# A change to a kernel

A Trainium2 kernel in raw Bass. Each change is traced through the code before it is run; then its result is given, and at the end why.

## The inputs

From the reference program:

~~~python
D_MODEL = 2048
BATCH = 1
SEQ = 256
DEPTH = 1
LRU_WIDTH = D_MODEL
LRU_HEADS = 16
LRU_HEAD_DIM = LRU_WIDTH // LRU_HEADS
CONV_W = 4
LRU_C = 8.0
HEAD_DIM = 128
N_Q_HEADS = 16
N_KV_HEADS = 4
GQA_GROUP = N_Q_HEADS // N_KV_HEADS
WINDOW = 128
ATTN_WIDTH = N_Q_HEADS * HEAD_DIM
KV_WIDTH = N_KV_HEADS * HEAD_DIM
N_BRANCHES = 2
C_IN = 2 * LRU_WIDTH + ATTN_WIDTH + 2 * KV_WIDTH + N_BRANCHES * D_MODEL
SPLITS = tuple(np.cumsum([LRU_WIDTH, LRU_WIDTH, ATTN_WIDTH, KV_WIDTH, KV_WIDTH]).tolist())
FFN_HIDDEN = int(math.ceil(8 * D_MODEL / 3 / 256) * 256)
N_MOD = 6
EPS = 1e-6
HYENA_WIDTH = 1024
CONV_WIDTH = 3
FILTER_EMB_DIM = 33
FILTER_HIDDEN = 64
DECAY_TARGET = 1e-2
FAST_DECAY_PCT = 0.3
SLOW_DECAY_PCT = 1.5
DECAY_SHIFT = 0.05
N_HEADS = 8
QK_NOPE_DIM = 128
QK_ROPE_DIM = 64
V_HEAD_DIM = 128
Q_LORA_RANK = 512
KV_LORA_RANK = 256
ROPE_THETA = 10000.0
Q_BLOCK = 128
ATTN_WIDTH_2 = N_HEADS * V_HEAD_DIM
MIX_WIDTH = HYENA_WIDTH + ATTN_WIDTH_2
D_FF = 5632
def setup_inputs(seed=0):
    out = dict(first_inputs(seed))
    for name, value in second_inputs(seed + 1).items():
        if name != "x":
            out[name + "_2"] = value
    return out
def setup_inputs(seed=0):
    import zlib
    import numpy as np
    out = dict(_drawn_inputs(seed))
    spreads = {}
    factors = {'norm1_g': 3.307,
     'b_in': 3.093,
     'conv_b': 3.752,
     'lru_ba': 8.0,
     'lru_bx': 8.0,
     'sinks': 6.008,
     'norm2_g': 3.456,
     'q_norm_gain_2': 7.015,
     'ffn_conv_b_2': 5.156,
     'filt_b1_2': 2.819}
    for name, (base, spread) in spreads.items():
        noise = np.random.default_rng([zlib.crc32(name.encode()), seed]).standard_normal(out[name].shape)
        drawn = base * np.exp(spread * noise) if base else spread * noise
        out[name] = __import__('jax').numpy.asarray(drawn.astype(out[name].dtype))
    for name, factor in factors.items():
        out[name] = (out[name] * factor).astype(out[name].dtype)
    return out
~~~

## The kernel

This version passes the check below. Parts that the changes do not touch are left out, as marked.

~~~python
from collections import defaultdict
from contextlib import ExitStack
import numpy as np
import concourse.bass as bass
import concourse.mybir as mybir
F32 = mybir.dt.float32
F32R = mybir.dt.float32r
ALU = mybir.AluOpType
ACT = mybir.ActivationFunctionType
AX = mybir.AxisListType
P = 128
S = 256
# ... lines 13 to 25 left out
PV = {}
_n = 0
for _name, _w in [("norm1_g", 16), ("b_in", 88), ("conv_w", 64), ("conv_b", 16), ("lru_ba", 16), ("lru_bx", 16),
                  ("lru_lambda", 16), ("norm2_g", 16), ("c", 16), ("ada_b", 96), ("sinks", 16),
                  ("pre_mix_gain_2", 16), ("hyena_conv_w_2", 72), ("hyena_conv_b_2", 24), ("hyena_bias_2", 8),
# ... lines 31 to 35 left out
class Signal:
    def __init__(self, sem, by=1):
        self.sem, self.by, self.n, self.after = sem, by, 0, {}
    def __call__(self, *names):
        self.n += self.by
        for name in names:
            self.after[name] = self.n
        return self.sem, self.by
    def __getitem__(self, name):
        return self.sem, self.after.get(name, 0)
    def last(self):
        return self.sem, self.n
# ... lines 48 to 53 left out
class Waits:
    def __init__(self, e):
        self.e, self.seen = e, {}
    def wait_ge(self, sem, v):
        if v > self.seen.get(id(sem), 0):
            self.e.wait_ge(sem, v)
            self.seen[id(sem)] = v
# ... lines 61 to 69 left out
class Background:
# ... lines 71 to 74 left out
    def step(self):
        self.steps += 1
        if self.first:
            if next(self.first[0], "end") == "end":
                self.first.pop(0)
            return
        for x in self.second[:self.width]:
            if self.steps - x[1] >= SPACE[self.width]:
                x[1] = self.steps
                if next(x[0], "end") == "end":
# ... lines 85 to 89 left out
class Soon:
# ... lines 91 to 94 left out
    def step(self):
        self.left[:] = [g for g in self.left if next(g, "end") != "end"]
# ... lines 97 to 157 left out
def gemm_order():
# ... lines 159 to 174 left out
    g += [(("x0", j), 16) for j in range(8)] + [(("mx", n), 16) for n in range(4)]
# ... lines 176 to 184 left out
def width(key):
    return MOVING.get(key[0], P)
# ... lines 187 to 195 left out
    banks, before, half, half_before, holder, n, m, halves_of = {}, {}, {}, {}, [None] * 4, 0, 0, [None] * 2
# ... lines 197 to 237 left out
    slot, before, last, n, u = {}, {}, [None] * USLOTS, 0, 0
# ... lines 239 to 266 left out
def ramp_steps():
    out, begun, ready = [], 0, 0
    for j in range(KT):
        row = []
        while ready < min(j + 4, KT):
            if begun < KT:
                row.append(("begin", begun))
                begun += 1
            if begun > ready + 1 or begun == KT:
                row.append(("end", ready))
                ready += 1
        out.append(row)
# ... lines 279 to 283 left out
def _program(nc, d, out, ctx):
# ... lines 285 to 292 left out
    def signal(name, by=1):
        s = Signal(ctx.enter_context(nc.semaphore("s_" + name)), by)
# ... lines 295 to 318 left out
    PVT = sb("PVT", [P, NPV])
# ... lines 320 to 324 left out
    AUX = sb("AUX", [P, 4 * S])
    SQ = [AUX[:, S * i:S * (i + 1)] for i in range(2)]
    SA, INV = AUX[:, 2 * S:3 * S], AUX[:, 3 * S:4 * S]
# ... lines 328 to 339 left out
    def pv(name, j=0, n=1):
        return PVT[:, PV[name] + j:PV[name] + j + n]
# ... lines 342 to 398 left out
    UT, X0 = G1[:, 0:8, :], G1[:, 8:16, :]
# ... lines 400 to 404 left out
    CI = [G3[:, 2048 + 264 * i:2048 + 264 * i + 258] for i in range(3)]
# ... lines 406 to 437 left out
    loaded = {k: signal("load_" + k, 16) for k in ("pv", "z", "w3", "cs", "win", "id", "x", "lw", "mask", "row1", "row2",
# ... lines 439 to 464 left out
    fn = signal("act_func")
# ... lines 466 to 472 left out
    sv = signal("dve_small")
# ... lines 474 to 478 left out
    ev = signal("dve_gemm")
    cv = signal("dve_conv")
# ... lines 481 to 493 left out
    def freed(key, tb):
        if key in GROUPS[0]:
            return [eu[key]]
        if key[0] == "mx":
            return [ev[key] if tb else ev["mx half", key[1]], sqr["m", tb, key[1]]]
        if key[0] in ("wo", "fd"):
            return [rs[key, tb]]
        if key[0] in ("ml", "lo", "ma", "ao"):
            return [(ev if key[0] in ("ml", "ma") else el)[key, tb]]
        if key[0] in ("fg", "fu"):
            return [(fn if key[0] == "fg" else el)["f", key[1], tb]]
        return [(ea if key[0] in ("cq", "ck", "vn") else ev)[key]]
    def sync(e):
        w = Waits(e)
        e.dma_start(PVT[:, :], d["pv"]).then_inc(*loaded["pv"]("pv"))
# ... lines 509 to 527 left out
    def pool(e):
# ... lines 529 to 544 left out
        for n in range(6):
            if n >= 2:
                w.wait_ge(*ev[("ml", n - 2), 1])
            e.dma_start(MIXROW[:, n % 2, :], d["mixrow"][n]).then_inc(*loaded[f"mix{n % 2}"](n))
        def gate_row(g, row, name):
# ... lines 550 to 552 left out
            e.dma_start(row, gate_dram[g].to_broadcast([P, DM])).then_inc(*loaded[name](name))
        w.wait_ge(*pvp["a", 15])
        gate_row("g1", ROW1, "row1")
        for n in (6, 7):
            w.wait_ge(*ev[("ma", n - 6), 1])
# ... lines 558 to 573 left out
        w.wait_ge(*ev[("mx", 3)])
# ... lines 575 to 580 left out
    def tensor(e):
# ... lines 582 to 595 left out
        def columns(n, last=False):
# ... lines 597 to 726 left out
        def group(keys, X, name, turn_half, make, row):
# ... lines 728 to 763 left out
            for kt, key, whi, wlo, names in sorted(tiles((KT - 2, KT - 1)), key=lambda x: keys.index(x[1])):
                w.wait_ge(*xl[name, kt])
                last = kt == KT - 1
                if key == keys[1] and not last:
                    row()
# ... lines 769 to 806 left out
        def filters():
            for n in range(4):
# ... lines 809 to 811 left out
                w.wait_ge(*sv["fz"])
# ... lines 813 to 833 left out
        def sum_of(name, acc, n):
# ... lines 835 to 837 left out
            w.wait_ge(*sv["one"])
# ... lines 839 to 841 left out
        def warm(n):
            w.wait_ge(*sv["one"])
# ... lines 844 to 854 left out
        for kind in FRONT:
            next(xt if kind == "x" else flt)
        for kind in LATER:
            next(xt if kind == "x" else flt)
        first_tiles(0, NU * KT)
        assert next(flt, None) is None and next(xt, None) is None
        misc = Ring(MB, BANK)
        misc.until = [(eu, ("u", 2 * i + 1)) for i in range(4, 8)]
        def lru():
            for t in range(STEPS):
                for h in range(16):
                    if t == GATED[h] - 1:
# ... lines 867 to 869 left out
                        w.wait_ge(*cv["u", h])
# ... lines 871 to 874 left out
        def v_turn(g):
            b, old = misc.take(("v", g), cp, ("v", g))
            w.wait_ge(*old)
            w.wait_ge(*ev["kv", 4 + g])
# ... lines 879 to 885 left out
        def head(h):
# ... lines 887 to 889 left out
            w.wait_ge(*ev["q", h])
            w.wait_ge(*ev["kv", g])
# ... lines 892 to 987 left out
        def row_of(name, signal=cp, until=None):
            b, old = misc.take(("row", name), signal, until or ("row", name))
# ... lines 990 to 994 left out
            m.then_inc(*summed(("row", name)))
# ... lines 996 to 1028 left out
        def head2(h):
            b, old = misc.take(("score2", h), exa, ("b", h))
            w.wait_ge(*old)
            w.wait_ge(*ev["qn", h])
            w.wait_ge(*ev["kn", h])
# ... lines 1034 to 1120 left out
        spec = spectrum()
        for j in range(8):
# ... lines 1123 to 1125 left out
            gemm(("x0", j), XA, ALLK)
            if j == 0:
                u_turn(7)
            next(spec, None)
            for i in INVERSE.get(j, []):
# ... lines 1131 to 1154 left out
    def scalar(e):
# ... lines 1156 to 1188 left out
        def half(key, bias=None, scale=None):
            kw = {} if bias is None else {"bias": bias}
            kw |= {} if scale is None else {"scale": scale}
            w.wait_ge(*mm[key])
            if HALF_BEFORE[key]:
                w.wait_ge(*ev[HALF_BEFORE[key]])
            e.activation(half_of(key), bank_of(key)[:, S:2 * S], ACT.Identity, **kw).then_inc(*eh(key))
        def square(name, i, acc, src, scale=None):
            kw = {} if scale is None else {"scale": scale}
# ... lines 1198 to 1203 left out
        def sum_root(name, o, n):
            w.wait_ge(*summed[name])
            w.wait_ge(*sv["eps"])
            e.activation(o, BANK["sum", name][:, 0:2], ACT.Sqrt, scale=1.0 / n, bias=EPSC).then_inc(*rt(name))
# ... lines 1208 to 1210 left out
        def root(name, n, tb=None):
            w.wait_ge(*(sqr[name, 1, 0] if PARTS[name] == 1 else sqa[event_of(name, tb)]))
            w.wait_ge(*sv["eps"])
            e.activation(rooted(name, tb), total(name, tb), ACT.Sqrt, scale=1.0 / n, bias=EPSC).then_inc(
# ... lines 1215 to 1217 left out
        def gained(X, kt, name, turns, j, i, gain):
            w.wait_ge(*turned[turns, j])
            e.activation(X[kt][:, 0:S], BANK[turns, j][:, i * S:(i + 1) * S], ACT.Identity,
                         scale=gain).then_inc(*xh((name, kt)))
        w.wait_ge(*loaded["pv"]["pv"])
        e.activation(SM[:, 0:16], pv("c", 0, 16), ACT.Silu).then_inc(*sl("c"))
# ... lines 1224 to 1226 left out
        e.activation(lp[0], pv("lru_lambda", 0, 16), ACT.Abs).then_inc(*sl("abs"))
        w.wait_ge(*sl["abs"])
        e.activation(lp[1], lp[0], ACT.Exp, scale=-1.0).then_inc(*sl("exp"))
# ... lines 1230 to 1233 left out
        w.wait_ge(*sv["fz"])
        e.activation(fs[:, 3, :], fs[:, 1, :], ACT.Identity, scale=pv("filt", 4)).then_inc(*sl("minus"))
# ... lines 1236 to 1244 left out
        def x_turns():
# ... lines 1246 to 1251 left out
            for n in range(2):
                for tb in range(2):
                    c = slice(1024 * n, 1024 * (n + 1))
                    e.activation(XS[:, tb, c], RES[:, tb, c], ACT.Copy, scale=inverse_of("x", tb)).then_inc(
# ... lines 1256 to 1262 left out
        def h_made(i):
            w.wait_ge(*sv["sc1", i])
            w.wait_ge(*cp["x", i // 2])
            e.activation(xt_[i], xt_[i], ACT.Identity, scale=SC[:, i:i + 1], bias=MOD[:, 2 * i:2 * i + 1]).then_inc(*hx(i))
# ... lines 1267 to 1270 left out
        next(xt)
        for kind in FRONT:
            next(xt if kind == "x" else flt)
        for kind in LATER:
            next(xt if kind == "x" else flt)
# ... lines 1276 to 1281 left out
        assert next(flt, None) is None and next(xt, None) is None
# ... lines 1283 to 1285 left out
        for o in range(NU):
# ... lines 1287 to 1290 left out
            e.activation(UP[o][:, 3:3 + S], bank_of(("u", o))[:, o % 2 * S:(o % 2 + 1) * S], ACT.Identity,
                         bias=pv("b_in", o)).then_inc(*eu(("u", o)))
        def modulated(what, i):
            if what == "begin":
# ... lines 1295 to 1297 left out
                kw = {"scale": SC[:, i:i + 1], "bias": MOD[:, 48 + i:49 + i]}
                e.activation(XA[i][:, 0:S], src, ACT.Identity, **kw).then_inc(*xh(("h2", i)))
                w.wait_ge(*xl["h2", i - 4])
                e.activation(TEMP["h2", i], src, ACT.Identity, **kw).then_inc(*ta(("h2", i)))
        def lru():
            for t in range(STEPS):
                for h in range(16):
                    if t == GATED[h]:
# ... lines 1306 to 1310 left out
                        e.activation(R4[:, c], BANK["lru", h][:, 0:S], ACT.Sigmoid, bias=pv("lru_ba", h))
                        e.activation(I4[:, c], BANK["lru", h][:, S:2 * S], ACT.Sigmoid,
                                     bias=pv("lru_bx", h)).then_inc(*lra(("gate", h)))
                for q in range(4):
                    R4, T4, A4 = LS[:, 2 * (q % 2), :], LS[:, 4, :], LS[:, 5, :]
                    if t == LAST[q] + 1:
                        w.wait_ge(*lra["gate", 4 * q + 3])
                        w.wait_ge(*sv["sp"])
                        if q >= 1:
                            w.wait_ge(*lrv["scan", 4 * q - 1])
                        for j in range(4):
                            h, c = 4 * q + j, slice(j * S, (j + 1) * S)
                            i = e.activation(T4[:, c], R4[:, c], ACT.Tanh, scale=SP[:, h:h + 1])
                        i.then_inc(*lra(("tanh", q)))
                    if t == LAST[q] + 3:
                        for j in range(4):
                            h, c = 4 * q + j, slice(j * S, (j + 1) * S)
                            i = e.activation(A4[:, c], R4[:, c], ACT.Exp, scale=SN[:, h:h + 1])
# ... lines 1329 to 1344 left out
        for o in range(8):
            units(("kv", o))
            half(("kv", o), bias=pv("b_in", 48 + o))
            if o >= 5:
                v_turn(o - 5)
        def head(h):
# ... lines 1351 to 1353 left out
            e.activation(p[:, 0:P], p[:, 0:P], ACT.Exp, bias=x[:, 0:1], accum_out=x[:, 2:3])
            e.activation(p[:, P:P + S], p[:, P:P + S], ACT.Exp, bias=x[:, 1:2], accum_out=x[:, 3:4])
            e.activation(x[:, 4:6], x[:, 0:2], ACT.Exp, bias=pv("sinks", h)).then_inc(*exa(("a", h)))
# ... lines 1357 to 1366 left out
        for o in range(16):
            units(("q", o))
            half(("q", o), bias=pv("b_in", 32 + o))
# ... lines 1370 to 1374 left out
        for o in range(16):
            units(("gt", o))
            half(("gt", o), bias=pv("b_in", 16 + o))
            t = TEMP["gt", o]
            w.wait_ge(*ev["gt", o])
            e.activation(t, t, ACT.Gelu_apprx_tanh).then_inc(*fn(("gt", o)))
            soon.add(split(XB, o, t, "yl", el, ("gt", o)))
        def gate(key, n, o):
            for tb in range(2):
                w.wait_ge(*ev[key, tb])
                e.activation(o[:, tb, :], o[:, tb, :], ACT.Sigmoid).then_inc(*fn((key, tb)))
# ... lines 1386 to 1390 left out
        def gate_turned(g):
            w.wait_ge(*ev["gt", 15])
# ... lines 1393 to 1414 left out
        def later_square(name, i, acc, src, signal, event, scale=None):
            w.wait_ge(*signal[event])
            square(name, i, acc, src, scale)
# ... lines 1418 to 1434 left out
        def h2_half(tb, kts):
# ... lines 1436 to 1439 left out
            w.wait_ge(*sv["sc2"])
            for i in kts:
                w.wait_ge(*turned["h2", i // 2, tb])
                src, c = BANK["h2", i // 2, tb][:, i % 2 * P:(i % 2 + 1) * P], slice(tb * P, (tb + 1) * P)
                kw = {"scale": SC[:, i:i + 1], "bias": MOD[:, 48 + i:49 + i]}
                e.activation(XA[i][:, c], src, ACT.Identity, **kw).then_inc(*xh(("h2", i, tb)))
                if tb:
                    continue
                e.activation(TEMP["h2", i][:, c], src, ACT.Identity, **kw).then_inc(*ta(("h2", i, tb)))
# ... lines 1449 to 1467 left out
        def first_out(n):
# ... lines 1469 to 1475 left out
            for j in (2 * n, 2 * n + 1):
                for i in range(2):
                    gained(XA, 2 * j + i, "xn", "xn", j, i, pv("pre_mix_gain_2", 2 * j + i))
                yield
        def first_roots():
            for _ in range(3):
                yield
            w.wait_ge(*sv["t2g"])
# ... lines 1484 to 1493 left out
        for ci, ch in enumerate(CHUNKS):
            for c in HIDDEN[ci]:
# ... lines 1496 to 1501 left out
                for tb in range(2):
                    e.activation(FH[:, tb, :], bank_of(("fg", c), tb), ACT.Silu).then_inc(*fn(("f", c, tb)))
# ... lines 1504 to 1515 left out
        def by_tokens(key, o, name):
# ... lines 1517 to 1520 left out
            for tb in range(2):
                e.activation(o[:, tb, :], bank_of(key, tb)[:, 0:width(key)], ACT.Identity,
                             scale=inverse_of("g", tb)).then_inc(*ea(*([key, (key, tb)] if tb else [(key, tb)])))
# ... lines 1524 to 1536 left out
        def row_of(name, o):
            w.wait_ge(*summed["row", name])
            copy(o, BANK["row", name][:, 0:S]).then_inc(*cp(("row", name)))
        def c_gained(j):
            w.wait_ge(*mm[("fd", 2, 3)])
            for i in range(2):
                k = 2 * j + i
                gained(XB, k, "c", "c", j, i, pv("q_norm_gain_2", k) if j < 2 else pv("kv_norm_gain_2", i))
# ... lines 1545 to 1550 left out
            w.wait_ge(*md[11])
            for tb in range(2):
                copy(vt2[:, tb, chunk(n)], bank_of(("vn", n), tb)).then_inc(
                    *ea(*([("vn", n)] if tb else [("vn half", n)])))
        def head2(h):
            p, x, b = PB2[h % 3], ST2[h % 3], BANK["score2", h]
            yield
            w.wait_ge(*at_["max2", h])
            w.wait_ge(*mm[("qp", 0)])
            if h >= 3:
                w.wait_ge(*ptp["b", h - 3])
                w.wait_ge(*oc["b", h - 3])
            for qb in range(2):
                c = slice(qb * S, (qb + 1) * S)
                t = e.activation(p[:, c], b[:, c], ACT.Exp, bias=x[:, qb:qb + 1], scale=SC2,
                                 accum_out=x[:, 2 + qb:3 + qb])
            t.then_inc(*exa(("b", h)))
            yield
            yield
            w.wait_ge(*ptp["b", h])
            if h >= 3:
                w.wait_ge(*pvp["b", h - 3])
            copy(PT2[h % 3], BANK["p2", h]).then_inc(*ptc(("b", h)))
            yield
            w.wait_ge(*pvp["b", h])
            w.wait_ge(*at_["inv2", h])
            for qb in range(2):
                c = slice(qb * P, (qb + 1) * P)
                t = e.activation(QN[:, h, c], BANK["o2", h][:, c], ACT.Identity, scale=x[:, 4 + qb:5 + qb])
            t.then_inc(*oc(("b", h)))
        units(("h1", 0))
        w.wait_ge(*stored["g2"])
        half(("h1", 0))
        row_of("t2", INV[:, :])
        c_gained(2)
        units(("h2", 0))
        half(("h2", 0))
        c_gained(0)
        c_gained(1)
        units(("h1", 1))
        half(("h1", 1))
        u_turn(0)
        units(("h2", 1))
        half(("h2", 1))
        bg.width = 3
        for n in range(2):
            units(("vn", n))
            v_out(n)
        for h in range(8):
            half(("kn", h))
            if h % 4 == 1:
                units(("kn", h - 1))
        for h in range(8):
            units(("qn", h))
            half(("qn", h))
        units(("qp", 0))
        for j in range(2, 8):
            units(("h1", j))
            half(("h1", j))
            if j == 2:
                for i in range(2):
                    w.wait_ge(*turned["qp", i])
                    copy(QP[:, 2 * i:2 * i + 2, :].rearrange("p a n -> p (a n)"), BANK["qp", i]).then_inc(*cp(("qp", i)))
                for h in range(8):
                    bg.later(head2(h))
            u_turn(j - 1)
            units(("h2", j))
            half(("h2", j))
        bg.drain()
        def spectrum():
            w.wait_ge(*pvp["b", 7])
            for ch in range(2):
                for a in range(2):
                    w.wait_ge(*ufp[ch, a, 0])
                    copy(UF[:, a, 0, chunk(ch)], BANK["uf", ch, a, 0]).then_inc(*ufa((ch, a)))
                yield
                yield
        spec = spectrum()
        for j in range(7):
            if j == 4:
# ... lines 1631 to 1636 stand in the diff
                w.wait_ge(*pvp["b", 7])
                for tb in range(2):
                    token_square("o", tb, j, QN[:, 4 * j:4 * j + 4, tb * P:(tb + 1) * P],
                                 ACC[:, 0, 512:1024].rearrange("p (h n) -> p h n", h=4))
            next(spec, None)
            for i in INVERSE.get(j, []):
                w.wait_ge(*hv["yx", i])
                square("y", i, SA[:, :], UT[:, i, :])
        def attended(*kts):
            for i in kts:
                gained(XA, i, "mx", "y2", i // 2, i % 2, pv("attn_out_gain_2", i))
        u = BEGIN["mx", 0]
        boundary(BEGIN["x0", 7][0])
        w.wait_ge(*mm[("x0", 7)])
        attended(0, 1, 2, 3)
        half(("x0", 7))
        boundary(BEGIN["x0", 7][1])
        assert next(spec, None) is None
        attended(4, 5)
        boundary(u[0])
        attended(6, 7)
        boundary(u[1])
        w.wait_ge(*hv["yx", 7])
        square("y", 7, SA[:, :], UT[:, 7, :])
        boundary(u[2])
        sum_root("y", YROOT, 1024)
        for p in range(4):
            for i in (8 + 2 * p, 9 + 2 * p):
                scaled(XA, i, "mx", i)
            boundary(u[3 + p])
        boundary(u[7])
        for n in range(3):
            if n:
                units(("mx", n))
            w.wait_ge(*mm[("mx", n)])
            w.wait_ge(*hv["uf", 1, 1])
            for tb in range(2):
                token_square("m", tb, n, bank_of(("mx", n), tb), JUNK3)
        root_table()
        def hn_half(tb, kts):
            for i in kts:
                w.wait_ge(*turned["hn", i // 2, tb])
                e.activation(XA[i][:, tb * P:(tb + 1) * P], BANK["hn", i // 2, tb][:, i % 2 * P:(i % 2 + 1) * P],
                             ACT.Identity, scale=pv("pre_ffn_gain_2", i)).then_inc(*xh(("hn", i, tb)))
        def mixed_squares(n):
            for tb in range(2):
                token_square("h", tb, n, RES[:, tb, chunk(n)], JUNK3)
        def mixed(what, i):
            if what == "begin":
                gained(XA, i, "hn", "hn", i // 2, i % 2, pv("pre_ffn_gain_2", i))
                if i % 4 == 3:
                    mixed_squares(i // 4)
            elif i == 15:
                root("h", DM)
        key = ("mx", 3)
        rest = BEGIN[key][-3:]
        units(key, False, slice(-3))
        w.wait_ge(*mm[key, "half"])
        token_square("m", 0, 3, bank_of(key, 0), JUNK3)
        root("m", DM, 0)
        boundary(rest[0])
        boundary(rest[1])
        hn_half(0, range(EARLY))
        w.wait_ge(*mm[key])
        token_square("m", 1, 3, bank_of(key, 1), JUNK3)
        root("m", DM, 1)
        boundary(rest[2])
        hn_half(1, range(EARLY))
        mixed_squares(0)
        group(GROUPS[-1], mixed, EARLY)
        row_of("h", INV2)
        for ci, ch in enumerate(CHUNKS):
            for j, hh in enumerate(ch):
                if hh == 1:
                    boundary(BEGIN["gg", 2][0])
                units(("gg", hh), part=slice(hh == 2, None))
                half(("gg", hh))
                units(("gu", hh), part=slice(0, 1))
                t = CO2[hh % 2]
                w.wait_ge(*cv["gg", hh])
                e.activation(t, t, ACT.Gelu_apprx_tanh).then_inc(*fn(("gg", hh)))
# ... lines 1718 to 1721 left out
            for n in range(4):
                key = ("gd", ci, n)
                if key in BY_HALF:
                    root_table()
                    units(key, True, slice(-3))
                    w.wait_ge(*ev["gd half", n])
# ... lines 1728 to 1731 left out
                    w.wait_ge(*ev[key])
# ... lines 1733 to 1736 left out
                if ci == 2:
                    for tb in range(2):
                        w.wait_ge(*ev["gd", 2, n] if tb else ev["gd half", n])
                        token_square("e", tb, n, FT[:, tb, chunk(n)], JUNK3)
        assert fed[0] == NUNITS
    def vector(e):
# ... lines 1743 to 1746 left out
        convs = [0]
        def tt(o, a, b, op):
            return e.tensor_tensor(o, a, b, op)
        def stt(o, a, s, b, op0, op1):
            return e.scalar_tensor_tensor(out=o, in0=a, scalar=s, in1=b, op0=op0, op1=op1)
# ... lines 1752 to 1781 left out
        def mod_sum(s):
# ... lines 1783 to 1787 left out
            tt(MOD[:, c], MOD[:, c], pv("ada_b", 8 * s, 8), ALU.add).then_inc(*md(s))
        def boundary(u):
            bg.step()
            for s in ADA_SUM.get(u, ()):
# ... lines 1792 to 1810 left out
        def out_of(key, o, scale=None):
            w.wait_ge(*eh[key])
            b, t = bank_of(key), half_of(key)
            if scale is None:
                return tt(o, b[:, 0:S], t, ALU.add).then_inc(*ev(key))
            return stt(o, b[:, 0:S], scale, t, ALU.mult, ALU.add).then_inc(*ev(key))
# ... lines 1817 to 1831 left out
        def diagonal(name, stat, inverse):
            t, old = temps.take(("diagonal", name), summed, ("row", name))
# ... lines 1834 to 1838 left out
        def low(X, kt, name, turns, j, i, gain):
            w.wait_ge(*xh[name, kt | 1])
            stt(X[kt][:, S:2 * S], BANK[turns, j][:, i * S:(i + 1) * S], gain, X[kt][:, 0:S].bitcast(F32),
                ALU.mult, ALU.subtract).then_inc(*xl((name, kt)))
        e.memset(ONE[:, :], 1.0).then_inc(*sv("one"))
        e.memset(EPSC, EPS).then_inc(*sv("eps"))
        def chain(ins):
            ins.then_inc(*sv())
            w.wait_ge(*sv.last())
        def filter_arg(i):
            k = 2 * i
            r = slice(0, P if i else 64)
            freq, bias = (PVT[r, PV["filt"] + x:PV["filt"] + x + 1] for x in (k, k + 1))
            w.wait_ge(*loaded["pv"]["pv"])
            w.wait_ge(*flp["layer", i])
            arg, t1 = fs[r, 0, :], fs[r, 2, :]
            ts(arg, BANK["layer", i][r, 0:S], bias, freq, ALU.add, ALU.mult).then_inc(*fv(("layer", i)))
# ... lines 1856 to 1863 left out
            for c in (c1, c2, c3):
                w.wait_ge(*fv.last())
                stt(arg, t1, -c, arg, ALU.mult, ALU.add).then_inc(*fv())
# ... lines 1867 to 1872 left out
        e.memset(fs[64:P, 1, 0:1], 0.0).then_inc(*sv("fz"))
# ... lines 1874 to 1883 left out
        def h_scale(kt):
            w.wait_ge(*adv[FIRST_END[kt]])
            for i in range(2):
                c, n = 2 * kt + i, (FRONT_ENTRIES * kt + 2 * i) % (2 * ADA_PARTS)
                stt(MOD[:, c:c + 1], AP_[:, n:n + 1], pv("ada_b", c), AP_[:, n + 1:n + 2], ALU.add, ALU.add).then_inc(
                    *md(*([("f", kt)] if i else [])))
            w.wait_ge(*md["f", kt])
            stt(SC[:, kt:kt + 1], MOD[:, 2 * kt + 1:2 * kt + 2], 1.0, pv("norm1_g", kt), ALU.add,
                ALU.mult).then_inc(*sv(("sc1", kt)))
# ... lines 1893 to 1900 left out
        def softplus():
# ... lines 1902 to 1911 left out
            yield chain(ts(lp[0], pv("lru_lambda", 0, 16), -1.0, 0.0, ALU.mult, ALU.max))
            yield chain(stt(lp[0], lp[4], 2.0, lp[0], ALU.mult, ALU.add))
            ts(SP, lp[0], 8.0, None, ALU.mult).then_inc(*sv())
            ts(SN, lp[0], -8.0, None, ALU.mult).then_inc(*sv("sp"))
        def up_edges():
            w.wait_ge(*flp["kf", 7])
            for h in range(16):
                e.memset(UP[h][:, 0:3], 0.0).then_inc(*sv(("up", h)))
# ... lines 1920 to 1933 left out
        for n in range(SOONER, START):
# ... lines 1935 to 1937 left out
            if n >= SMALL:
                next(small, None)
            if n == FIRST_END.get(PLAN[n][1]):
# ... lines 1941 to 1947 left out
        assert next(small, None) is None
# ... lines 1949 to 1956 left out
        def scale_of(g, first, name):
            w.wait_ge(*md[first // 8])
            w.wait_ge(*md[first // 8 + 1])
            stt(SC, MOD[:, first:first + 16], 1.0, pv(g, 0, 16), ALU.add, ALU.mult).then_inc(*sv(name))
        def conv4(h):
            s = UP[h]
            w.wait_ge(*(eu if h < NU else ev)["u", h])
            w.wait_ge(*sv["up", h])
            w.wait_ge(*stored["kf"])
            taps = [pv("conv_w", k * 16 + h) for k in range(4)]
            ts(Y[:, h, :], s[:, 0:S], taps[0], pv("conv_b", h), ALU.mult, ALU.add).then_inc(*cv())
            for k in range(1, 4):
                w.wait_ge(*cv.last())
                stt(Y[:, h, :], s[:, k:k + S], taps[k], Y[:, h, :],
                    ALU.mult, ALU.add).then_inc(*(cv(("u", h)) if k == 3 else cv()))
        def lru():
            for t in range(STEPS):
# ... lines 1974 to 1976 left out
                for q in range(4):
# ... lines 1978 to 1981 left out
                    if t == LAST[q] + 3:
                        w.wait_ge(*lra["square", q])
                        stt(T4, R4, 1.0, T4, ALU.add, ALU.mult).then_inc(*lrv(("t4", q)))
# ... lines 1985 to 1997 left out
        for o in range(8):
            units(("kv", o))
            if o < 4:
                out_of(("kv", o), kT[:, o, :])
            else:
                t, old = temps.take(("v", o - 4), turned, ("v", o - 4))
                w.wait_ge(*old)
                out_of(("kv", o), t)
        def head(h):
# ... lines 2007 to 2012 left out
            stt(p[:, 0:P], b[:, 0:P], SCALE, mask[:, P:2 * P], ALU.mult, ALU.add).then_inc(*at_())
            stt(p[:, P:P + S], b[:, P:P + S], SCALE, mask, ALU.mult, ALU.add).then_inc(*at_())
# ... lines 2015 to 2018 left out
            ts(x[:, 0:2], x[:, 0:2], pv("sinks", h), -1.0, ALU.max, ALU.mult).then_inc(*at_(("mask", h)))
# ... lines 2020 to 2031 left out
        for o in range(16):
            units(("q", o))
            w.wait_ge(*lrp[o])
            out_of(("q", o), QT[:, o, :])
# ... lines 2036 to 2043 left out
        for o in range(16):
# ... lines 2045 to 2047 left out
            out_of(("gt", o), t)
            w.wait_ge(*fn["gt", o])
            tt(t, t, Y[:, o, :], ALU.mult).then_inc(*el(("gt", o)))
            soon.add(split(XB, o, t, "yl"))
        def biased(key, n, o):
            w.wait_ge(*mm[key])
            w.wait_ge(*loaded[f"mix{n % 2}"][n])
            for tb in range(2):
                tt(o[:, tb, :], bank_of(key, tb), MIXROW[:, n % 2, :], ALU.add).then_inc(*ev((key, tb)))
        for n in range(4):
# ... lines 2058 to 2062 left out
            for tb in range(2):
                w.wait_ge(*fn[("ml", n), tb])
# ... lines 2065 to 2082 left out
        for n in range(4):
# ... lines 2084 to 2087 left out
            for tb in range(2):
                w.wait_ge(*fn[("ma", n), tb])
# ... lines 2090 to 2095 left out
        def gated(key, n, row, tb):
            w.wait_ge(*(mm[key] if tb else mm[key, "half"]))
            b = bank_of(key, tb)
            tt(b, b, row[:, chunk(n)], ALU.mult).then_inc(*ev((key, "gated", tb)))
        def gated_in(key, n, tbs):
            w.wait_ge(*rs.last())
            for tb in tbs:
                w.wait_ge(*ev[key, "gated", tb])
                tt(RES[:, tb, chunk(n)], RES[:, tb, chunk(n)], bank_of(key, tb),
                   ALU.add).then_inc(*rs(*([key, (key, tb)] if tb else [(key, tb)])))
        def residual(key, n, row):
            w.wait_ge(*mm[key])
            for tb in range(2):
                gated(key, n, row, tb)
# ... lines 2110 to 2176 left out
        def first_out(n):
# ... lines 2178 to 2184 left out
            for j in (2 * n, 2 * n + 1):
                for i in range(2):
                    low(XA, 2 * j + i, "xn", "xn", j, i, pv("pre_mix_gain_2", 2 * j + i))
                yield
        def first_norms():
# ... lines 2190 to 2194 left out
            ts(rooted("g"), total("f"), EPS / DM, EPS * EPS, ALU.mult, ALU.add).then_inc(*sv())
            w.wait_ge(*sv.last())
            stt(rooted("g"), total("g"), 1.0 / DM, rooted("g"), ALU.mult, ALU.add).then_inc(*sv("t2g"))
# ... lines 2198 to 2217 left out
        for ci, ch in enumerate(CHUNKS):
            for c in HIDDEN[ci]:
# ... lines 2220 to 2223 left out
                for tb in range(2):
                    w.wait_ge(*fn["f", c, tb])
# ... lines 2226 to 2234 left out
        def scaled_begin(src, gain, inv, name, i):
            t, old = temps.take((name, i), xl, (name, i))
            w.wait_ge(*old)
            stt(t, src, gain, inv, ALU.mult, ALU.mult).then_inc(*tv((name, i)))
# ... lines 2239 to 2241 left out
        def conv_edges(ins):
            for s in ins:
                e.memset(s[:, 0:1], 0.0)
                e.memset(s[:, 257:258], 0.0).then_inc(*sv())
        def conv3(key, ins, o, wname, bname, j, n, by=None):
            s = ins[convs[0] % 3]
            convs[0] += 1
            w.wait_ge(*cv.last())
            out_of(key, s[:, 1:1 + S])
            w.wait_ge(*ev.last())
            w.wait_ge(*sv.last())
            if by is not None:
                tt(s[:, 1:1 + S], s[:, 1:1 + S], by, ALU.mult).then_inc(*cv())
                w.wait_ge(*cv.last())
            ts(o, s[:, 0:S], pv(wname, j), pv(bname, j), ALU.mult, ALU.add).then_inc(*cv())
            for k in (1, 2):
                w.wait_ge(*cv.last())
                stt(o, s[:, k:k + S], pv(wname, k * n + j), o, ALU.mult, ALU.add).then_inc(*(cv(key) if k == 2 else cv()))
# ... lines 2260 to 2262 left out
        conv_edges(CI)
# ... lines 2264 to 2285 left out
        def c_low(j):
            for i in range(2):
                k = 2 * j + i
                low(XB, k, "c", "c", j, i, pv("q_norm_gain_2", k) if j < 2 else pv("kv_norm_gain_2", i))
        def hyena1(j):
            units(("h1", j))
            w.wait_ge(*hv.last())
            w.wait_ge(*cp["row", "t2"])
            conv3(("h1", j), CI, CO[j % 2], "hyena_conv_w_2", "hyena_conv_b_2", 8 + j, 24, by=INV[:, :])
        def hyena2(j):
            units(("h2", j))
            conv3(("h2", j), CI, UT[:, j, :], "hyena_conv_w_2", "hyena_conv_b_2", 16 + j, 24, by=INV[:, :])
            w.wait_ge(*cv.last())
# ... lines 2299 to 2304 left out
            w.wait_ge(*at_.last())
            ts(x[:, 0:2], x[:, 0:2], -SC2, None, ALU.mult).then_inc(*at_(("max2", h)))
            yield
            yield
            w.wait_ge(*exa["b", h])
            if h >= 3:
                w.wait_ge(*oc["b", h - 3])
            e.reciprocal(x[:, 4:6], x[:, 2:4]).then_inc(*at_(("inv2", h)))
            yield
            yield
        w.wait_ge(*sqr["k", 1, 0])
        hyena1(0)
        c_low(2)
        hyena2(0)
        c_low(0)
        c_low(1)
        hyena1(1)
        w.wait_ge(*turned["pe"])
        tb_ = BANK["pe"]
        e.tensor_copy(kpz[0:64, 0, :], tb_[0:64, 0:S]).then_inc(*mv())
        e.tensor_copy(kpz[64:128, 1, :], tb_[64:128, 0:S]).then_inc(*mv("kp"))
        hyena2(1)
        soon.all()
        bg.width = 3
        w.wait_ge(*xl["xn", 15])
        for n in range(2):
            units(("vn", n))
        for h in range(8):
            out_of(("kn", h), KN[:, h, :])
            if h % 4 == 1:
                units(("kn", h - 1))
        for h in range(8):
            units(("qn", h))
            out_of(("qn", h), QN[:, h, :])
        units(("qp", 0))
        key = ("qp", 0)
        w.wait_ge(*mm[key])
        def heads_of(x):
            return x.rearrange("p (h n) -> p h n", h=8)
        for tb in range(2):
            cos, sin = (rope[:, tb, a, :].unsqueeze(1).to_broadcast([P, 8, 64]) for a in range(2))
            w.wait_ge(*mv.last())
            rotated(heads_of(qp[:, tb, :]), heads_of(qr), heads_of(bank_of(key, tb)), cos, sin, ev,
                    [key] if tb else [], [("qp", tb)])
        for j in range(2, 8):
            hyena1(j)
            if j == 2:
                for h in range(8):
                    bg.later(head2(h))
            hyena2(j)
        bg.drain()
        def spectrum():
            w.wait_ge(*loaded["kf"]["kf"])
            w.wait_ge(*pvp["b", 7])
            for ch in range(2):
                c = chunk(ch)
                for a in range(2):
                    w.wait_ge(*ufa[ch, a])
                    w.wait_ge(*ufp[ch, a, 1])
                    tt(UF[:, a, 1, c], UF[:, a, 0, c], BANK["uf", ch, a, 1], ALU.subtract).then_inc(*hv())
                    w.wait_ge(*hv.last())
                    tt(UF[:, a, 0, c], UF[:, a, 0, c], BANK["uf", ch, a, 1], ALU.add).then_inc(*hv(("fold", ch, a)))
                for f in range(2):
                    ur, vv, kr, ki = UF[:, 0, f, c], UF[:, 1, f, c], KF[:, 0, f, c], KF[:, 1, f, c]
                    w.wait_ge(*hv.last())
                    tt(prod[:, 0, :], ur, ki, ALU.mult).then_inc(*hv())
                    tt(prod[:, 1, :], vv, ki, ALU.mult).then_inc(*hv())
                    w.wait_ge(*hv.last())
                    tt(ur, ur, kr, ALU.mult).then_inc(*hv())
                    tt(vv, vv, kr, ALU.mult).then_inc(*hv())
                    w.wait_ge(*hv.last())
                    tt(ur, ur, prod[:, 1, :], ALU.add).then_inc(*hv())
                    tt(vv, prod[:, 0, :], vv, ALU.subtract).then_inc(*hv(("uf", ch, f)))
                    yield
        def inverse(j):
            w.wait_ge(*cp["ut", j])
            w.wait_ge(*ivp[j])
            stt(UT[:, j, :], UT[:, j, :], pv("hyena_bias_2", j), BANK["inv", j][:, 0:S],
                ALU.mult, ALU.add).then_inc(*hv(("y", j)))
        def by_x0(j):
# ... lines 2385 to 2390 stand in the diff
                add_parts("o")
            if j == 5:
                invert("o")
                w.wait_ge(*iv["o"])
                for tb in range(2):
# ... lines 2396 to 2407 stand in the diff
        u = BEGIN["mx", 0]
        boundary(BEGIN["x0", 7][0])
        attended(0, 1, 2, 3)
        conv3(("x0", 7), CI, X0[:, 7, :], "hyena_conv_w_2", "hyena_conv_b_2", 7, 24, by=INV[:, :])
        boundary(BEGIN["x0", 7][1])
        assert next(spec, None) is None
        attended(4, 5)
        inverse(7)
        by_x0(7)
        attended(6)
        add_sum("y", 7, SA[:, :])
        attended(7)
        boundary(u[0])
        w.wait_ge(*rt["y"])
        e.reciprocal(YINV, YROOT).then_inc(*iv("y"))
        diagonal("y", "y", YINV)
        boundary(u[1])
        w.wait_ge(*summed["row", "y"])
        w.wait_ge(*hv["yx", 7])
        for p in range(4):
            for i in (8 + 2 * p, 9 + 2 * p):
                scaled_begin(UT[:, i - 8, :], pv("hyena_out_gain_2", i - 8), BANK["row", "y"][:, 0:S], "mx", i)
            if p:
                boundary(u[1 + p])
            for i in (8 + 2 * p, 9 + 2 * p):
                scaled_end(XA, i, "mx")
        for v in u[5:]:
            boundary(v)
        def mixed_gain(n, tb):
            w.wait_ge(*sqr["m", tb, n])
            tt(MXT[:, tb, chunk(n)], bank_of(("mx", n), tb), GAINM[:, chunk(n)],
               ALU.mult).then_inc(*ev(*([("mx", n)] if tb else [("mx half", n)])))
        def mixed_in(n, tbs=(0, 1)):
            w.wait_ge(*rs["x1", 1])
            for tb in tbs:
                w.wait_ge(*(ev["mx", n] if tb else ev["mx half", n]))
                stt(RES[:, tb, chunk(n)], MXT[:, tb, chunk(n)], inverse_of("m", tb), RES[:, tb, chunk(n)], ALU.mult,
                    ALU.add).then_inc(*rs(("h", n, tb)))
        def hn_low(tb, kts):
            c = slice(tb * P, (tb + 1) * P)
            for i in kts:
                w.wait_ge(*xh["hn", i | 1, tb])
                stt(XA[i][:, S + tb * P:S + (tb + 1) * P], BANK["hn", i // 2, tb][:, i % 2 * P:(i % 2 + 1) * P],
                    pv("pre_ffn_gain_2", i), XA[i][:, c].bitcast(F32), ALU.mult, ALU.subtract).then_inc(
                        *xl(("hn", i) if tb else ("hn", i, tb)))
        for n in range(3):
            if n:
                units(("mx", n))
            w.wait_ge(*tv["mx", 15])
            w.wait_ge(*loaded["gainm"]["gainm"])
            for tb in range(2):
                mixed_gain(n, tb)
        def mixed(what, i):
            if what == "begin":
                if i % 4 == 0 and i < 12:
                    mixed_in(i // 4 + 1)
            else:
                low(XA, i, "hn", "hn", i // 2, i % 2, pv("pre_ffn_gain_2", i))
                if i == 15:
                    add_parts("h")
                    invert("h")
                    diagonal("h", "h", inverse_of("h"))
        key = ("mx", 3)
        rest = BEGIN[key][-3:]
        units(key, False, slice(-3))
        add_parts("m", 0)
        mixed_gain(3, 0)
        invert("m", 0)
        w.wait_ge(*iv["m", 0])
        mixed_in(0, (0,))
        boundary(rest[0])
        boundary(rest[1])
        hn_low(0, range(EARLY))
        add_parts("m", 1)
        mixed_gain(3, 1)
        invert("m", 1)
        w.wait_ge(*iv["m", 1])
        mixed_in(0, (1,))
        mixed_in(1)
        hn_low(1, range(EARLY))
        boundary(rest[2])
        group(GROUPS[-1], mixed, EARLY)
        w.wait_ge(*cv.last())
        conv_edges(CI2)
        def ffn_sum(ci, n, tb):
            key, c = ("gd", ci, n), chunk(n)
            w.wait_ge(*ev.last())
            t = (tt(FT[:, tb, c], FT[:, tb, c], bank_of(key, tb), ALU.add) if ci
                 else e.tensor_copy(FT[:, tb, c], bank_of(key, tb)))
            t.then_inc(*ev(key if tb else ("gd half", n)))
        def ffn_gain(n, tbs=(0, 1)):
            w.wait_ge(*loaded["gain"]["gain"])
            w.wait_ge(*ev.last())
            for tb in tbs:
                tt(OUT[:, tb, chunk(n)], FT[:, tb, chunk(n)], GAIN[:, chunk(n)], ALU.mult).then_inc(*el(("gain", n, tb)))
        for ci, ch in enumerate(CHUNKS):
            for j, hh in enumerate(ch):
# ... lines 2505 to 2508 left out
                w.wait_ge(*cp["row", "h"])
                conv3(("gg", hh), CI2, t, "ffn_conv_w_2", "ffn_conv_b_2", hh, NHID, by=INV2)
# ... lines 2511 to 2513 left out
                out_of(("gu", hh), t2_)
                w.wait_ge(*ev.last())
                tt(t2_, t2_, INV2, ALU.mult).then_inc(*el())
                w.wait_ge(*el.last())
                w.wait_ge(*fn["gg", hh])
# ... lines 2519 to 2530 left out
        for tb in range(2):
# ... lines 2532 to 2543 left out
            for n in range(4):
                stt(OUT[:, tb, chunk(n)], OUT[:, tb, chunk(n)], inverse_of("e", tb), RES[:, tb, chunk(n)], ALU.mult,
# ... lines 2546 to 2565 left out
INVERSE = {3: [0], 4: [1, 2], 5: [3, 4], 6: [5, 6], 7: [7]}
# ... lines 2567 to 2617 left out
def layout(x):
# ... lines 2619 to 2633 left out
    a["pv"] = np.ascontiguousarray(np.concatenate([cols[k] for k in PV], axis=1))
# ... lines 2635 to 2687 left out
~~~

## The check

Each version is built for the chip and then run in the instruction-level simulator with its race detector on. The run must end, and the outputs must be finite and agree with the reference within bounds. A version can fail by a data race, a semaphore race, a deadlock, NaN or inf, wrong values, a read of memory that it has not written, or a refusal by the build. The simulator fills memory that was never written with NaN and refuses most reads of bytes that still belong to an earlier tile.

## Change 1, to the kernel above

~~~diff
--- before.py
+++ after.py
@@ -1631,6 +1631,9 @@
                 root("o", 1024)
             units(("x0", j))
             half(("x0", j))
+            w.wait_ge(*cv["row", j])
+            e.activation(X0[:, j, :], CI[(16 + j) % 3][:, 0:S], ACT.Identity, scale=pv("hyena_conv_w_2", j),
+                         bias=pv("hyena_conv_b_2", j)).then_inc(*fn(("tap", j)))
             if j == 0:
                 u_turn(7)
             if j < 2:
@@ -2385,6 +2388,22 @@
             w.wait_ge(*hv["y", j])
             w.wait_ge(*cv["x0", j])
             tt(UT[:, j, :], UT[:, j, :], X0[:, j, :], ALU.mult).then_inc(*hv(("yx", j)))
+        def x0_begin(j):
+            s = CI[convs[0] % 3]
+            convs[0] += 1
+            w.wait_ge(*cv.last())
+            out_of(("x0", j), s[:, 1:1 + S])
+            w.wait_ge(*ev.last())
+            w.wait_ge(*sv.last())
+            tt(s[:, 1:1 + S], s[:, 1:1 + S], INV[:, :], ALU.mult).then_inc(*cv(("row", j)))
+            return s
+        def x0_end(j, s):
+            o = X0[:, j, :]
+            w.wait_ge(*fn["tap", j])
+            for k in (1, 2):
+                w.wait_ge(*cv.last())
+                stt(o, s[:, k:k + S], pv("hyena_conv_w_2", k * 24 + j), o, ALU.mult, ALU.add).then_inc(
+                    *(cv(("x0", j)) if k == 2 else cv()))
         spec = spectrum()
         for j in range(7):
             if j == 3:
@@ -2396,12 +2415,16 @@
                     c = slice(tb * P, (tb + 1) * P)
                     ts(QN[:, :, c], QN[:, :, c], inverse_of("o", tb), None, ALU.mult).then_inc(*tv(("o", tb)))
             units(("x0", j))
-            conv3(("x0", j), CI, X0[:, j, :], "hyena_conv_w_2", "hyena_conv_b_2", j, 24, by=INV[:, :])
-            next(spec, None)
+            s = x0_begin(j)
+            if j % 2:
+                next(spec, None)
             for i in INVERSE.get(j, []):
                 inverse(i)
                 by_x0(i)
                 add_sum("y", i, SA[:, :])
+            x0_end(j, s)
+            if j % 2 == 0:
+                next(spec, None)
         def attended(*kts):
             for i in kts:
                 low(XA, i, "mx", "y2", i // 2, i % 2, pv("attn_out_gain_2", i))
~~~

### Trace

1. Diff, in order.
 - Scalar loop `for j in range(7)`: after `half(("x0", j))` there is a new wait on `cv["row", j]`. A new ACTIVATE then reads `CI[(16 + j) % 3][:, 0:S]`, writes `X0[:, j, :]`, and increments `fn` under `("tap", j)`.
 - Vector, new `x0_begin(j)`: takes a CI slot, runs `out_of`, multiplies by `INV`, and increments `cv` under `("row", j)`.
 - Vector, new `x0_end(j, s)`: waits for the tap, then runs taps 1 and 2 into `X0[:, j, :]`; the second increments `cv` under `("x0", j)`.
 - Vector loop: `conv3` is replaced by `x0_begin` before the `INVERSE` loop and `x0_end` after it. `next(spec, None)` comes before that loop for odd j and after `x0_end` for even j.

2. Slot index. Is `(16 + j) % 3` the slot that vector takes? `convs[0]` starts at 0. `hyena1` and `hyena2` each run for j = 0, 1 and 2..7, which is 8 + 8 = 16 `conv3` calls. `x0_begin(0)` therefore takes slot 16 % 3 = 1, j = 3 takes 19 % 3 = 1, and j = 6 takes 22 % 3 = 1. The later `conv3(("x0", 7), ...)` sees 23. Both sides agree.

3. Contents of the slot for the tap. Columns 0:S are column 0 (the edge memset) and columns 1..255 (the row). `x0_begin` waits `sv.last()` and `ev.last()` before the multiply, and the multiply increments `("row", j)`. Scalar waits for that value, so both the edge and the row are complete before the ACTIVATE reads. Each CI is 258 columns wide, so reading 0:256 is in bounds, and `s[:, 2:258]` in `x0_end` ends exactly at the edge.

4. Reuse of the slot. Slot 1 of j = 0 is rewritten at j = 3 by `out_of`. Could the scalar tap of j = 0 still be reading? Vector passed `w.wait_ge(*fn["tap", 0])` in `x0_end(0)`, before j = 3. Could vector's own taps still be reading? `x0_begin` waits `cv.last()` first, and at that point this is the last tap of the preceding j. That covers it.

5. Operands. The ACTIVATE has SBUF input and output, with [P, 1] scale and bias from `PVT`. The Trainium skill states that ACTIVATE computes `func(scale * in + bias)` and takes per-partition pointers for both, so tap 0 is w0*x + b, the same value as the `ts` in `conv3`. Bank order is untouched, because `out_of` still reads the bank after `eh`.

6. First trips, for blocking between scalar and vector. At j = 0, scalar runs `half`, which increments `eh`, then waits for row 0. Vector waits `eh`, writes the row and increments. Scalar taps and increments `fn`. `INVERSE.get(0, [])` is empty, so vector goes to `x0_end(0)`, passes the tap wait, increments `("x0", 0)`, and then takes spec step 1. Scalar's spec step supplies `ufa` after the tap and needs nothing from a later vector step. Nothing blocks here.

7. Spec steps before the first inverse. Vector's generator yields four times. j = 0 takes step 1 (after the end), j = 1 step 2 (before), j = 2 step 3 (after), j = 3 step 4 (before the inverse loop). At j = 3, `inverse(0)` therefore follows all four steps, as it did before the change.

8. Middle trip, j = 3, `INVERSE[3] = [0]`. `by_x0(0)` waits `cv["x0", 0]`, which was issued in `x0_end(0)`. `add_sum("y", 0, ...)` does not wait for scalar's `square("y", 0)`. Scalar reaches that after its tap of j = 3, which needs only row 3, already issued by `x0_begin(3)`. So there is no cycle between the engines in this trip.

9. j = 4, `[1, 2]`: `("x0", 1)` and `("x0", 2)` come from earlier trips. j = 5, `[3, 4]`: also earlier trips. Both are satisfied.

10. Last trip, j = 6, `INVERSE[6] = [5, 6]`. Here i equals j for the second entry. Is `("x0", 6)` incremented before `by_x0(6)`? The vector order is now `x0_begin(6)`, `inverse(5)`, `by_x0(5)`, `add_sum` 5, `inverse(6)`, `by_x0(6)`, `add_sum` 6, `x0_end(6)`. `by_x0` contains `w.wait_ge(*cv["x0", j])`. The only increment under `("x0", 6)` is the k == 2 instruction in `x0_end(6)`, which stands later on the same vector queue. In the old loop `conv3(("x0", 6), ...)` stood ahead of the `INVERSE` loop, so the wait was met.

11. Does that wait carry the real value, or 0 because the name is unknown when it is traced? `__getitem__` returns `self.after.get(name, 0)`. In the passing code, `pool` and `tensor` are written before `scalar` and `vector`, yet wait on names such as `ev["q", h]` and `cv["u", h]` that vector defines later. Scalar and vector also wait on each other's names (`ev` in `half`, `eh` in `out_of`): in whichever is traced first, those waits can only be effective if values from an earlier counting pass are kept. The line that does so is left out, but `Background`, `freed` and `tensor` depend on it throughout. So `cv["x0", 6]` resolves to its true count.

12. The numbers at that point. Let `cv` be N after the `("row", 6)` increment. `x0_end` adds 1 for k = 1 and 1 for k = 2, so `("x0", 6)` is N + 2. `by_x0(6)` waits for N + 2 while `cv` stands at N. `Waits.seen` cannot skip it, because vector has not waited for N + 2 before. `cv` is vector's own signal, so no other engine raises it. The Vector queue is strict FIFO, and the blocked wait holds back the two instructions that would satisfy it.

13. Knock-on. Scalar, after tap 6 and its spec step, waits `hv["yx", 6]` from the blocked `by_x0(6)` and also stops. The outcome does not depend on timing.

14. j = 7 is outside the loop: `conv3(("x0", 7), ...)` precedes `by_x0(7)`, so that place is sound.

15. Other candidates. The write of `X0[:, j, :]` moves to scalar, while vector's taps wait for `fn["tap", j]` and `by_x0` waits on `cv`, so those accesses are ordered. Earlier owners of that half of G1 are in lines left out, but scalar comes after vector's row j through the semaphore. No earlier fault was found.

16. Weighing: the self-wait at j = 6 is certain on every schedule, and no race met before it was found. The forecast is that vector waits for its own later increment and the run never ends.

Verdict before the run: it deadlocks (chance of passing: 3 in 100).

### Result

The version deadlocked.

~~~text
DeadlockException: Deadlock detected!
simulate(): machine quiescent with 6 timeline(s) still parked — deadlock:
  Core 0: DVE waits for an instruction of its own.
  Core 0: DVE is stuck at I-9938 (TensorTensor, kernel.py:1752): s_dve_conv (Sem176) is 147 and must be >= 149. DVE I-9943 (TensorScalarPtr, kernel.py:1754) would add 1, but comes 3 instructions after this wait, on the same engine; 181 more instructions would add to it.
  Core 0: ACT is stuck at I-5047 (EventSemaphore, just before kernel.py:1203): s_dve_hyena (Sem182) is 53 and must be >= 54. DVE I-9938 (TensorTensor, kernel.py:1752) would add 1, but DVE is stuck at it; 2 more instructions would add to it.
  Core 0: PE is stuck at I-21368 (EventSemaphore, just before kernel.py:587): s_dve_x_lo (Sem174) is 120 and must be >= 121. DVE I-9948 (TensorScalarPtr, kernel.py:1754) would add 1, but comes 6 instructions after I-9938, where DVE is stuck; 79 more instructions would add to it.
  Core 0: SP is stuck at I-1624 (DMACopy, kernel.py:527): s_dve_lo (Sem166) is 586 and must be >= 587. DVE I-9946 (TensorTensor, kernel.py:1752) would add 1, but comes 5 instructions after I-9938, where DVE is stuck; 293 more instructions would add to it.
  Core 0: PL is stuck at I-11750 (DMACopy, kernel.py:575): s_dve_gemm (Sem175) is 129 and must be >= 138. DVE I-9954 (TensorTensor, kernel.py:1752) would add 1, but comes 10 instructions after I-9938, where DVE is stuck; 120 more instructions would add to it.
~~~

## Trying a fix

Steps 10 and 12 found this: DVE's I-9938 is `by_x0(6)`, with `s_dve_conv` at 147 for N and 149 for N + 2; I-9943 is in `x0_end(6)`. The repair must issue both taps before `by_x0(6)`; doing so only where `i == j` keeps the other overlaps.

~~~diff
--- before.py
+++ after.py
@@ -2421,7 +2421,10 @@
             for i in INVERSE.get(j, []):
                 inverse(i)
+                if i == j:
+                    x0_end(j, s)
                 by_x0(i)
                 add_sum("y", i, SA[:, :])
-            x0_end(j, s)
+            if j not in INVERSE.get(j, []):
+                x0_end(j, s)
             if j % 2 == 0:
                 next(spec, None)
~~~

At j = 6 vector now issues both taps after `inverse(6)` and before `by_x0(6)`. The tap they await needs only row 6, already issued by `x0_begin(6)`, and each j still ends exactly once, so the counts hold. Slot reuse stays behind `fn["tap", j]`. The remaining risk is a fault hidden after the old stopping point, likely small because the call for j = 7 is unchanged. Chance of passing: 92 in 100.

The patched version passed the check.

The pass confirms the order at j = 6 in the simulator, race detector included; the patched version was not run on a chip. The patch cures the fault and adds no order beyond need. `by_x0(6)` reads what the taps write, so no overlap that was possible is given up; `inverse(5)` to `inverse(6)` still stand between row and taps. `INVERSE` shows no other trip of `range(7)` that lists its own index.

## Why change 1 failed

The deciding rule is on the Trainium skill's page on PSUM: VectorE's queue is strict FIFO, so an instruction that waits for a later one on that queue never starts. In the passing kernel `conv3(("x0", j), ...)` stood ahead of the loop over `INVERSE` and protected the same wait. A chip would hang on the same self-wait (not run).

The trace in hindsight. The forecast was right, by the right cause; steps 10 and 12 decided it, and step 13's knock-on shows as ACT stuck on `s_dve_hyena`.

Step 11 rested on a left-out line for names resolved ahead; the count printed in the message settles it. Its support "`Background`, `freed` and `tensor` depend on it throughout" is too wide: the printed `step` of `Background` reads no Signal. Steps 8 and 15 touch left-out lines, for `add_sum` and for the earlier owners of G1. The patched version passing the check leaves no simulator fault at those places.

To carry over. When a producer is split and its second half moved behind a loop on the same in-order queue, look through the loop for any wait on what the second half increments (here, a trip of `INVERSE` that lists its own index), and check that the semaphore value it waits for is incremented earlier on that queue.
